# A change to a kernel

A Trainium2 kernel in Tile. Each change is traced through the code before it is run; then its result is given, and at the end why.

## The inputs

From the reference program:

~~~python
D_MODEL = 1024
BATCH = 1
SEQ = 1024
DEPTH = 2
HEAD_DIM = 64
SB_HEADS = 4
MLA_HEADS = 4
RWKV_HEADS = 8
SB_WIDTH = SB_HEADS * HEAD_DIM
MLA_WIDTH = MLA_HEADS * HEAD_DIM
RWKV_WIDTH = RWKV_HEADS * HEAD_DIM
MIX_WIDTH = SB_WIDTH + MLA_WIDTH + RWKV_WIDTH
MLA_Q_LORA = 192
MLA_KV_LORA = 128
MLA_NOPE_DIM = 64
MLA_ROPE_DIM = 32
MLA_V_DIM = HEAD_DIM
ROPE_THETA = 10000.0
RWKV_DECAY_LORA = 64
RWKV_AAA_LORA = 64
RWKV_GATE_LORA = 128
RWKV_GN_EPS = 64e-5
SB_COLS = 3 * SB_WIDTH
MLA_COLS = MLA_Q_LORA + MLA_KV_LORA + MLA_ROPE_DIM
RWKV_COLS = 3 * RWKV_WIDTH + RWKV_DECAY_LORA + RWKV_AAA_LORA + RWKV_GATE_LORA
IN_COLS = SB_COLS + MLA_COLS + RWKV_COLS
D_FF = 2816
CONV_WIDTH = 3
Q_BLOCK = 128
LN_EPS = 1e-5
RMS_EPS = 1e-6
DEEPNORM_ALPHA = (2 * DEPTH) ** 0.25
DEEPNORM_BETA = (8 * DEPTH) ** -0.25
kernel_name = "hymba_style_sb_mla_rwkv7_deepnorm_convffn"
_drawn_inputs = setup_inputs
def setup_inputs(seed: int = 0) -> dict:
    key = jax.random.key(seed)
    ks = iter(jax.random.split(key, 32))
    L = DEPTH
    def nrm(shape, scale):
        return jax.random.normal(next(ks), shape, jnp.float32) * scale
    def unif(shape, lo, hi):
        return jax.random.uniform(next(ks), shape, jnp.float32, lo, hi)
    return {
        "x": nrm((BATCH, SEQ, D_MODEL), 1.0),
        "w_in": nrm((L, D_MODEL, IN_COLS), D_MODEL ** -0.5),
        "mla_q_norm": 1.0 + nrm((L, MLA_Q_LORA), 0.02),
        "mla_w_uq": nrm((L, MLA_Q_LORA, MLA_HEADS * (MLA_NOPE_DIM + MLA_ROPE_DIM)), MLA_Q_LORA ** -0.5),
        "mla_kv_norm": 1.0 + nrm((L, MLA_KV_LORA), 0.02),
        "mla_w_ukv": nrm((L, MLA_KV_LORA, MLA_HEADS * (MLA_NOPE_DIM + MLA_V_DIM)), MLA_KV_LORA ** -0.5),
        "rwkv_mu": unif((L, RWKV_COLS), 0.0, 1.0),
        "rwkv_w0": unif((L, RWKV_WIDTH), -6.5, -1.5),
        "rwkv_w2": nrm((L, RWKV_DECAY_LORA, RWKV_WIDTH), 0.1),
        "rwkv_a0": nrm((L, RWKV_WIDTH), 0.1),
        "rwkv_a2": nrm((L, RWKV_AAA_LORA, RWKV_WIDTH), RWKV_AAA_LORA ** -0.5),
        "rwkv_g2": nrm((L, RWKV_GATE_LORA, RWKV_WIDTH), RWKV_GATE_LORA ** -0.5),
        "rwkv_k_k": 0.85 + nrm((L, RWKV_WIDTH), 0.05),
        "rwkv_k_a": 1.0 + nrm((L, RWKV_WIDTH), 0.05),
        "rwkv_r_k": nrm((L, RWKV_HEADS, HEAD_DIM), 0.1),
        "rwkv_gn_g": 1.0 + nrm((L, RWKV_WIDTH), 0.02),
        "rwkv_gn_b": nrm((L, RWKV_WIDTH), 0.02),
        "w_o": nrm((L, MIX_WIDTH, D_MODEL), MIX_WIDTH ** -0.5 * DEEPNORM_BETA),
        "ln1_g": 1.0 + nrm((L, D_MODEL), 0.02),
        "ln1_b": nrm((L, D_MODEL), 0.02),
        "ffn_w_up": nrm((L, D_MODEL, 2 * D_FF), D_MODEL ** -0.5),
        "ffn_conv_w": nrm((L, CONV_WIDTH, D_FF), CONV_WIDTH ** -0.5),
        "ffn_conv_b": nrm((L, D_FF), 0.02),
        "ffn_w_down": nrm((L, D_FF, D_MODEL), D_FF ** -0.5 * DEEPNORM_BETA),
        "ln2_g": 1.0 + nrm((L, D_MODEL), 0.02),
        "ln2_b": nrm((L, D_MODEL), 0.02),
    }
def setup_inputs(seed=0):
    import zlib
    import numpy as np
    out = dict(_drawn_inputs(seed))
    spreads = {}
    factors = {'mla_q_norm': 8.0,
     'mla_kv_norm': 8.0,
     'rwkv_w2': 8.0,
     'rwkv_a0': 7.674,
     'rwkv_k_k': 5.383,
     'rwkv_k_a': 5.048,
     'rwkv_gn_g': 8.0,
     'rwkv_gn_b': 8.0,
     'ffn_conv_b': 8.0}
    for name, (base, spread) in spreads.items():
        noise = np.random.default_rng([zlib.crc32(name.encode()), seed]).standard_normal(out[name].shape)
        drawn = base * np.exp(spread * noise) if base else spread * noise
        out[name] = __import__('jax').numpy.asarray(drawn.astype(out[name].dtype))
    for name, factor in factors.items():
        out[name] = (out[name] * factor).astype(out[name].dtype)
    return out
~~~

## The kernel

This version passes the check below. Parts that the changes do not touch are left out, as marked.

~~~python
import math
from contextlib import ExitStack
import numpy as np
import concourse.bass as bass
import concourse.tile as tile
from concourse import mybir
from concourse.masks import make_identity, make_causal_mask
F32 = mybir.dt.float32
F32R = mybir.dt.float32r
AF = mybir.ActivationFunctionType
ALU = mybir.AluOpType
AX = mybir.AxisListType
PSUM = bass.MemoryType.PSUM
DRAM = bass.MemoryType.DRAM
P = 128
S = 1024
D = 1024
L = 2
KT = D // P
NT = S // P
IN_COLS = 2912
SBQ, SBK, SBV = 0, 256, 512
CQ, CKV, KROPE = 768, 960, 1088
RW = 1120
RWKV_COLS = 1792
DFF = 2816
NF = DFF // P
C = 64
NCH = S // C
HC = NCH // 2
W2 = HC * C
ALPHA = (2 * L) ** 0.25
LN_EPS = 1e-5
RMS_EPS = 1e-6
GN_EPS = 64e-5
EC = math.exp(-0.5)
SPLIT_MLA = (0, 0)
SPLIT_STICK = (0, 4)
MLA_AHEAD = 4
STREAM_ORDER = (-3, 0, 0, 1)
Y_LAG = 2
PRIORITY = {
    "wload": 100,
    "x_transpose": 20,
    "ln_apply": -30,
    "mla_prep": -10,
    "av_store": 10,
    "rw_prep": 20,
    "rw_chain_q": 80,
    "w_transpose": -10,
    "rw_chain_y2": -60,
    "rw_chain_s": 40,
    "mix_load": -10,
}
def prioritized(f):
    off = PRIORITY[f.__name__]
    def g(self, *a, **kw):
        with self.tc.high_priority(offset=off):
            return f(self, *a, **kw)
    return g
class Body:
    def __init__(self, ctx, tc, a):
        self.ctx, self.tc, self.nc, self.a = ctx, tc, tc.nc, a
        self.n = 0
        self.ptags = {}
        self.rot = 0
        self.sq = 0
        self.sn = self.kn = 0
    def nm(self, s):
        self.n += 1
        return f"{s}_{self.n}"
    def pool(self, ctx, name, bufs=1, **kw):
        return ctx.enter_context(self.tc.tile_pool(name=self.nm(name), bufs=bufs, **kw))
    def t(self, pool, shape, tag, dt=F32, bufs=None):
        kw = {} if bufs is None else {"bufs": bufs}
        return pool.tile(shape, dt, tag=tag, name=self.nm(tag), **kw)
    def psum(self, ctx, **tags):
        ps = self.pool(ctx, "psum", space=PSUM)
        for t, (w, b) in tags.items():
            self.ptags[t] = (ps, w, b)
    def pst(self, tag):
        ps, w, b = self.ptags[tag]
        return self.t(ps, [P, w], "ps" + tag, bufs=b)
    def mm_ps(self):
        return self.pst("mm")
    def ps1(self):
        return self.pst("ps")
    def ps2(self):
        self.rot = (self.rot + 1) % 4
        return self.pst(("pa", "py", "pa", "pq")[self.rot])
    def constants(self):
        nc, ctx = self.nc, self.ctx
        self.cp = cp = self.pool(ctx, "const")
        self.dr = self.pool(ctx, "dram", space=DRAM)
        self.ident = self.t(cp, [P, P], "ident")
        make_identity(nc, self.ident)
        self.identr = self.t(cp, [P, P], "identr", F32R)
        nc.vector.tensor_copy(self.identr, self.ident)
        self.negm = self.t(cp, [P, P], "negm", F32R)
        with ExitStack() as c:
# ... lines 101 to 105 left out
        with ExitStack() as c:
# ... lines 107 to 110 left out
            nc.vector.tensor_copy(self.bonesr, b)
            nc.vector.scalar_tensor_tensor(self.cent, b, -1.0 / 64, self.ident, op0=ALU.mult, op1=ALU.add)
        self.ones = self.t(cp, [P, 1], "ones")
        nc.vector.memset(self.ones, 1.0)
# ... lines 115 to 126 left out
        pv = self.permr.rearrange("p (b h i) -> p b h i", h=2, i=16)
        iv = self.ident.rearrange("p (b h i) -> p b h i", h=2, i=16)
        nc.vector.tensor_copy(pv[:, :, 0, :], iv[:, :, 1, :])
        nc.vector.tensor_copy(pv[:, :, 1, :], iv[:, :, 0, :])
# ... lines 131 to 134 left out
    def params(self, l):
        nc, a, cp = self.nc, self.a, self.cp
        with ExitStack() as c:
# ... lines 138 to 142 left out
            for name, n in rows:
                src = a[name][l]
                if name == "rwkv_r_k":
                    src = src.rearrange("(r h) k -> r (h k)", h=2)
                else:
                    src = src.rearrange("(r p) -> r p", p=P)
                nc.sync.dma_start(r0[o : o + n, :], src)
# ... lines 150 to 159 left out
            pv = self.t(cp, [P, 2, P], f"pv{l}")
            for j, r in enumerate((r0, r1)):
                pt = self.ps1()
                nc.tensor.transpose(pt[:, :P], r, self.ident)
                nc.scalar.copy(pv[:, j, :], pt[:, :P])
            om = self.t(cp, [P, 30], f"om{l}")
            nc.vector.tensor_scalar(om[:, 0:14], pv[:, 0, 0:14], -1.0, 1.0, op0=ALU.mult, op1=ALU.add)
            ka, w0, a0 = off["rwkv_k_a"], off["rwkv_w0"], off["rwkv_a0"]
            nc.vector.tensor_scalar(om[:, 14:18], pv[:, 0, ka : ka + 4], -0.5, 1.0, op0=ALU.mult, op1=ALU.add)
            for d, o_ in ((18, ka), (22, w0), (26, a0)):
                nc.vector.tensor_scalar(om[:, d : d + 4], pv[:, 0, o_ : o_ + 4], 0.5, None, op0=ALU.mult)
        self.pv, self.off, self.om = pv, off, om
    def pp(self, name, i=0):
        c = self.off[name] + i
        return self.pv[:, 0, c : c + 1]
    def split(self, hi, lo, src, eng=None):
        self.nc.scalar.copy(hi, src)
        (eng or self.nc.vector).tensor_tensor(lo, src, hi.bitcast(F32), op=ALU.subtract)
    def mm3(self, out, lh, ll, rh, rl, start, stop):
        mm = self.nc.tensor.matmul
        mm(out, lh, rh, start=start, stop=False)
        mm(out, lh, rl, start=False, stop=False)
        mm(out, ll, rh, start=False, stop=stop)
    @prioritized
    def x_transpose(self, xt, i, tag="ps"):
        nc = self.nc
        for q in range(2):
            pt = self.pst(tag)
            for k in range(4):
                kk = 4 * q + k
                nc.tensor.transpose(pt[:, k * P : k * P + P], xt[:, kk * P : kk * P + P], self.ident)
            src = pt.rearrange("p (k t) -> p k t", t=P)
            sl = (slice(None), slice(4 * q, 4 * q + 4), slice(i * P, i * P + P))
            self.split(self.xTh[sl], self.xTl[sl], src)
    def new_xT(self, pool):
        self.xTh = self.t(pool, [P, KT, S], "xTh", F32R)
        self.xTl = self.t(pool, [P, KT, S], "xTl", F32R)
    def wtile(self, src, k=True, bufs=2):
        raw = self.t(self.wp, [P, S], "raw", bufs=2)
        hi = self.t(self.wp, [P, S], "whi" if k else "wdh", F32R, bufs=bufs)
        lo = self.t(self.wp, [P, S], "wlo" if k else "wdl", F32R, bufs=bufs)
        return raw, hi, lo
    @prioritized
    def wload(self, src, segs, eng=None):
        nc = self.nc
        raw, hi, lo = self.wtile(src)
        v = src.rearrange("(k p) c -> p k c", p=P)
        k3 = lambda t: t.rearrange("p (k c) -> p k c", c=P)
        o = 0
        for c0, n in segs:
            nc.sync.dma_start(k3(raw)[:, :, o : o + n], v[:, :, c0 : c0 + n])
            o += n
        self.split(hi, lo, raw, eng)
        return k3(hi), k3(lo)
    def proj_h(self, hi, lo, h):
        pt = self.mm_ps()
        s = slice(h * 512, h * 512 + 512)
        for k in range(KT):
            self.mm3(pt, hi[:, k, :], lo[:, k, :], self.xTh[:, k, s], self.xTl[:, k, s], k == 0, k == KT - 1)
        return pt
    def proj_copy(self, hi, lo, d):
        for h in range(2):
            self.nc.scalar.copy(d[:, h * 512 : h * 512 + 512], self.proj_h(hi, lo, h))
    def proj_T(self, hi, lo):
        pt = self.mm_ps()
        for h in range(2):
            s = slice(h * 512, h * 512 + 512)
            for k in range(KT):
                self.mm3(pt[:, s], hi[:, k, :], lo[:, k, :], self.xTh[:, k, s], self.xTl[:, k, s], k == 0, k == KT - 1)
        return pt
    def proj_sb(self, l, pool, step):
        nc, W = self.nc, self.a["w_in"][l]
        for j in range(2):
            for base, dst in ((SBQ, self.sqd), (SBK, self.skd)):
                hi, lo = self.wload(W, [(base + j * P, P)], nc.gpsimd)
                d = self.t(pool, [P, S], "pst", bufs=4)
                self.proj_copy(hi, lo, d)
                nc.sync.dma_start(dst[j], d)
                step(4)
        for j in range(2):
            hi, lo = self.wload(W, [(SBV + j * P, P)], nc.gpsimd)
            d = self.t(pool, [P, S], "pst", bufs=4)
            self.proj_copy(hi, lo, d)
            o = self.t(pool, [P, S], "pst", bufs=4)
            for q in range(2):
                pt = self.ps2()
                for i in range(4):
                    ii = 4 * q + i
                    nc.tensor.transpose(pt[:, i * P : i * P + P], d[:, ii * P : ii * P + P], self.ident)
                nc.vector.tensor_copy(o[:, q * 512 : q * 512 + 512], pt)
            step(4)
            nc.sync.dma_start(self.svd[j], o.rearrange("p (i v) -> p i v", v=P))
    def proj_mla(self, l, pool):
        nc, W = self.nc, self.a["w_in"][l]
        mc = []
        for j, segs in enumerate(([(CQ, P)], [(CQ + 128, 64), (KROPE, 64)], [(CKV, P)])):
            hi, lo = self.wload(W, segs)
            d = self.t(pool, [P, S], "pst", bufs=4)
            self.proj_copy(hi, lo, d)
            mc.append(d)
        return mc
    def proj_rw(self, l, j, pool, tag, eng=None):
        nc, W = self.nc, self.a["w_in"][l]
        hi, lo = self.wload(W, [(RW + j * P, P)], eng)
        d = self.t(pool, [P, S], tag, bufs=4 if tag == "pst" else 1)
        mu = self.pp("rwkv_mu", j)
        cl = self.t(self.cp, [P, 1], "shc", bufs=4)
        for h in range(2):
            o = h * 512
            ps = self.proj_h(hi, lo, h)
            nc.scalar.activation(d[:, o : o + 512], ps, AF.Identity, scale=self.om[:, j : j + 1])
            if h:
                nc.vector.tensor_tensor(d[:, o : o + 1], d[:, o : o + 1], cl, op=ALU.add)
            else:
                nc.vector.tensor_scalar(cl, ps[:, 511:512], mu, None, op0=ALU.mult)
            nc.vector.scalar_tensor_tensor(d[:, o + 1 : o + 512], ps[:, :511], mu, d[:, o + 1 : o + 512], op0=ALU.mult, op1=ALU.add)
        return d
    def attn_out(self, wt, nb, V, av):
        for j in range(nb):
            self.nc.tensor.matmul(av, V[:, j, :], wt[:, j, :], start=j == 0, stop=j == nb - 1)
    def pieces(self, LL):
        if LL <= 512:
            return [(0, LL)]
        n = 384 if LL == 640 else 512
        return [(0, n), (n, LL)]
    @prioritized
    def w_transpose(self, wt, w, nb, tag="av"):
        nc = self.nc
        for j0 in range(0, nb, 4):
            n = min(4, nb - j0)
            pt = self.pst(tag)
            for j in range(n):
                nc.tensor.transpose(pt[:, j * P : j * P + P], w[:, (j0 + j) * P : (j0 + j + 1) * P], self.ident)
            nc.scalar.copy(wt[:, j0 : j0 + n, :].rearrange("p a b -> p (a b)"), pt[:, : n * P])
        return wt
    def stick(self, wp, ip, hp):
        for pr in range(2):
            if hp == 0:
                self.sv = self.t(wp, [P, NT, P], "mv")
                self.nc.sync.dma_start(self.sv, self.svd[pr])
            V = self.sv
            qk = self.stick_qk(wp, pr, hp)
            for i in range(NT)[:: 1 - 2 * pr]:
                self.stick_block(i, pr, hp, qk, V, wp, ip)
                yield
    def stick_qk(self, wp, pr, hp):
        nc = self.nc
        rq, rk = (self.t(self.pp_, [P, S], "pst", bufs=4) for _ in range(2))
        hr = slice(hp * 64, hp * 64 + 64)
        for h in range(2):
            nc.sync.dma_start(rq[h * 64 : h * 64 + 64], self.sqd[pr][hr])
            nc.sync.dma_start(rk[h * 64 : h * 64 + 64], self.skd[pr][hr])
        q2, k2, kl = (self.t(wp, [P, S], f"{n}{hp}", F32R, bufs=1) for n in ("qh", "kh", "kl"))
        nc.scalar.copy(q2, rq)
        nc.scalar.copy(k2, rk)
        self.lo4(q2, rq, q2, slice(64, 128), SPLIT_STICK[pr])
        self.lo4(kl, rk, k2, slice(0, 128), SPLIT_STICK[pr])
        return q2, k2, kl
    def lo4(self, lo, src, hi, r, n):
        eng = self.nc.gpsimd if n else self.nc.vector
        w = S // max(n, 1)
        for o in range(0, S, w):
            s = slice(o, o + w)
            eng.tensor_tensor(lo[r, s], src[r, s], hi[r, s].bitcast(F32), op=ALU.subtract)
    def stick_block(self, i, pr, hp, qk, V, wp, ip):
        nc = self.nc
        mm = nc.tensor.matmul
        q2, k2, kl = qk
        nb, LL = i + 1, (i + 1) * P
        qs = slice(i * P, i * P + P)
        be = self.t(wp, [P, S], "mexp", bufs=3)
        n = self.sn = self.sn + 1
        self.kn += 1
        kp = self.kp3[self.kn % 3]
        for u, (a0, a1) in enumerate(self.pieces(LL)):
            self.sq = 1 - self.sq
            s = self.pst(("py", "pq")[self.sq])[:, : a1 - a0]
            mm(s, q2[:, qs], k2[:, a0:a1], start=True, stop=False)
            mm(s, q2[:, qs], kl[:, a0:a1], start=False, stop=True)
            nc.scalar.activation(be[:, a0:a1], s, AF.Tanh, scale=0.0625)
        self.stick_post(be, kp, i, LL, nb, n, V, hp, pr, wp)
    def stick_post(self, be, kp, i, LL, nb, n, V, hp, pr, wp):
        nc = self.nc
        dg = be[:, i * P : LL]
        nc.gpsimd.affine_select(out=dg, in_=dg, pattern=[[-1, P]], base=0, channel_multiplier=1, compare_op=ALU.is_gt, fill=-1.0)
        nc.vector.tensor_scalar(kp[:, : LL - 1], be[:, 1:LL], -0.5, 0.5, op0=ALU.mult, op1=ALU.add)
        kv = kp[:, : LL - 1][:, ::-1]
        nc.vector.tensor_tensor_scan(kv, kv, self.ones.to_broadcast([P, LL - 1]), 1.0, op0=ALU.mult, op1=ALU.mult)
        nc.vector.scalar_tensor_tensor(be[:, :LL], be[:, :LL], 1.0, kp[:, :LL], op0=ALU.add, op1=ALU.mult)
        wt = self.w_transpose(self.wt4[:, n % 6], be, nb, "pa")
        self.av_store(wt, nb, V, hp, self.mixd[pr], i, wp, "pa", 0.5)
    @prioritized
    def av_store(self, wt, nb, V, hp, dst, i, wp, tag, sc=1.0):
        nc = self.nc
        hr = slice(hp * 64, hp * 64 + 64)
        av = self.pst(tag)[:, :P]
        self.attn_out(wt, nb, V, av)
        ot = self.t(wp, [P, P], "avo", bufs=2)
        nc.scalar.mul(ot[hr], av[hr], sc)
        nc.sync.dma_start(dst[hr, i * P : i * P + P], ot[hr])
    def exact2(self, ps, st, src, tp, rows=slice(0, P)):
        hi, lo = (self.t(tp, [P, W2], n, F32R) for n in ("sh", "sl"))
        self.split(hi[rows], lo[rows], src)
        return lambda start, stop: (
            self.nc.tensor.matmul(ps, st, hi[rows], start=start, stop=False),
            self.nc.tensor.matmul(ps, st, lo[rows], start=False, stop=stop),
        )
    @prioritized
    def mla_prep(self, l, mc, kp, wp):
        nc, a = self.nc, self.a
        ip = self.ip
        wr = self.t(kp, [P, 1280], "wr")
        wh, wl = self.t(kp, [P, 1280], "wh", F32R), self.t(kp, [P, 1280], "wl", F32R)
        uq = a["mla_w_uq"][l].rearrange("k (h c) -> k h c", c=96)
        ukv = a["mla_w_ukv"][l].rearrange("k (h c) -> k h c", c=128)
        v4 = lambda t, o, n: t[:, o : o + n].rearrange("p (h c) -> p h c", h=4)
        nc.sync.dma_start(v4(wr, 0, 256), ukv[:, :, 0:64])
        nc.sync.dma_start(v4(wr, 256, 256), ukv[:, :, 64:128])
        for o, rows in ((512, slice(0, 128)), (896, slice(128, 192))):
            n = rows.stop - rows.start
            nc.sync.dma_start(v4(wr, o, 256)[:n], uq[rows, :, 0:64])
            nc.sync.dma_start(v4(wr, o + 256, 128)[:n], uq[rows, :, 64:96])
        self.split(wh[:, :896], wl[:, :896], wr[:, :896], nc.gpsimd)
        self.split(wh[0:64, 896:], wl[0:64, 896:], wr[0:64, 896:], nc.gpsimd)
        w = lambda o, n, r=P: (wh[:r, o : o + n], wl[:r, o : o + n])
        cos = self.t(kp, [P, S], "cos")
        sin = self.t(kp, [P, S], "sin")
# ... lines 387 to 389 left out
        A = self.t(ip, [P, 6, S], "Aa", F32R)
        mh, ml = [A[:, j] for j in range(3)], [A[:, 3 + j] for j in range(3)]
        def rms(js, n, gcol):
# ... lines 393 to 398 left out
            for s in halves:
                ps = self.ps2()
                for j, (q, rows) in enumerate(sqs):
                    self.exact2(ps, self.onesr[:rows, :], q[:rows, s], wp, slice(0, rows))(j == 0, j == len(sqs) - 1)
                nc.scalar.activation(r[:, s], ps, AF.Ln, scale=1.0 / n, bias=self.rmse)
            nc.scalar.activation(r, r, AF.Exp, scale=-0.5)
            for i, (j, rows) in enumerate(js):
                t = mc[j]
                nc.vector.scalar_tensor_tensor(t[:rows], t[:rows], self.pp(gcol, i)[:rows], r[:rows], op0=ALU.mult, op1=ALU.mult)
# ... lines 408 to 414 left out
        for s in halves:
            ps = self.ps2()
            self.mm3(ps, *w(768, 128), mh[0][:, s], ml[0][:, s], True, False)
            self.mm3(ps, *w(1152, 128, 64), mh[1][0:64, s], ml[1][0:64, s], False, True)
            nc.scalar.copy(qr[:, s], ps)
        for pr in range(2):
            for n, dst in (("q", self.mqd), ("k", self.mkd)):
                d = self.t(wp, [P, S], "mqk")
                for s in halves:
                    ps = self.ps2()
                    if n == "q":
                        self.mm3(ps, *w(512 + pr * P, P), mh[0][:, s], ml[0][:, s], True, False)
                        self.mm3(ps, *w(896 + pr * P, P, 64), mh[1][0:64, s], ml[1][0:64, s], False, True)
                        nc.scalar.copy(d[:, s], ps)
                    else:
                        self.mm3(ps, *w(pr * P, P), mh[2][:, s], ml[2][:, s], True, True)
                        nc.vector.tensor_copy(d[:, s], ps)
                for h in range(2):
                    nc.sync.dma_start(dst[2 * pr + h, 0:64, :], d[64 * h : 64 * h + 64, :])
        for s in halves:
            ps2 = self.ps2()
# ... lines 436 to 440 left out
        for i in range(0, NT, 2):
            V = self.t(wp, [P, 2, 256], "mvs")
            ps = self.ps2()
            for j in range(2):
                c = slice((i + j) * P, (i + j + 1) * P)
                self.mm3(ps[:, j * 256 : j * 256 + 256], mh[2][:, c], ml[2][:, c], *w(256, 256), True, True)
            nc.scalar.copy(V.rearrange("p i v -> p (i v)"), ps)
            for pr in range(2):
                nc.sync.dma_start(self.mvd[pr][:, i : i + 2], V[:, :, pr * P : pr * P + P])
        nc.vector.tensor_tensor(qr, qr, cos, op=ALU.mult)
        nc.vector.tensor_tensor(mc[1][rr], mc[1][rr], cos[rr], op=ALU.mult)
        nc.vector.tensor_tensor(qr, qr, t2, op=ALU.add)
        nc.vector.tensor_tensor(mc[1][rr], mc[1][rr], t3[rr], op=ALU.add)
        for h in range(4):
            nc.sync.dma_start(self.mqd[h, rr, :], qr[32 * h : 32 * h + 32])
            nc.sync.dma_start(self.mkd[h, rr, :], mc[1][rr])
    def mla(self, wp, hp):
        nc = self.nc
        r96 = slice(0, 96)
        for pr in range(2):
            if hp == 0:
                self.mv = self.t(wp, [P, NT, P], "mv")
                nc.sync.dma_start(self.mv, self.mvd[pr])
            V = self.mv
            rq, rk = (self.t(self.pp_, [P, S], "pst", bufs=4) for _ in range(2))
            nc.sync.dma_start(rq[r96], self.mqd[2 * pr + hp])
            nc.sync.dma_start(rk[r96], self.mkd[2 * pr + hp])
            qh, ql, kh, kl = (self.t(wp, [P, S], f"{n}{hp}", F32R, bufs=1) for n in ("qh", "ql", "kh", "kl"))
            eng = nc.gpsimd if pr else None
            for h, lo, r in ((kh, kl, rk), (qh, ql, rq)):
                nc.scalar.copy(h[r96], r[r96])
                self.lo4(lo, r, h, r96, SPLIT_MLA[pr])
            for i in range(NT)[:: 1 - 2 * pr]:
                self.mla_block(i, pr, hp, (qh[r96], ql[r96], kh[r96], kl[r96]), V, wp)
                yield
    def mla_block(self, i, pr, hp, qk, V, wp):
        nc = self.nc
        sc = 96 ** -0.5
        qh, ql, kh, kl = qk
        nb, LL = i + 1, (i + 1) * P
        qs = slice(i * P, i * P + P)
        st = self.t(wp, [P, 12], "mst", bufs=4)
        e = self.t(wp, [P, S], "mexp", bufs=3)
        pcs = self.pieces(LL)
        n = len(pcs)
        for u, (a0, a1) in enumerate(pcs):
            sp = self.pst("sc")
            s = sp[:, : a1 - a0]
            last = u == n - 1
            self.mm3(s, qh[:, qs], ql[:, qs], kh[:, a0:a1], kl[:, a0:a1], True, not last)
            if last:
                nc.tensor.matmul(sp[:, a1 - a0 - P : a1 - a0], self.identr, self.negm, start=False, stop=True)
            c = lambda o, u=u: st[:, o + u : o + u + 1]
            nc.vector.reduce_max(c(0), s, axis=AX.X)
            if u:
                nc.vector.tensor_scalar(c(2), c(0), -sc, st[:, 2:3], op0=ALU.mult, op1=ALU.min)
            else:
                nc.vector.tensor_scalar(c(2), c(0), -sc, None, op0=ALU.mult)
            nc.scalar.activation(e[:, a0:a1], s, AF.Exp, scale=sc, bias=c(2), accum_out=c(4))
        self.mla_post(st, e, pcs, n, nb, sc, pr, hp, i, V, wp)
    def mla_post(self, st, e, pcs, n, nb, sc, pr, hp, i, V, wp):
        nc = self.nc
        if n == 1:
            nc.vector.reciprocal(st[:, 6:7], st[:, 4:5])
        else:
            nc.scalar.activation(st[:, 7:8], st[:, 0:1], AF.Exp, scale=sc, bias=st[:, 3:4])
            nc.vector.scalar_tensor_tensor(st[:, 5:6], st[:, 4:5], st[:, 7:8], st[:, 5:6], op0=ALU.mult, op1=ALU.add)
            nc.vector.reciprocal(st[:, 6:7], st[:, 5:6])
        for u, (a0, a1) in enumerate(pcs):
            if u < n - 1:
                nc.vector.tensor_scalar(e[:, a0:a1], e[:, a0:a1], st[:, 7:8], st[:, 6:7], op0=ALU.mult, op1=ALU.mult)
            else:
                nc.vector.tensor_scalar(e[:, a0:a1], e[:, a0:a1], st[:, 6:7], None, op0=ALU.mult)
        self.sn += 1
        wt = self.w_transpose(self.wt4[:, self.sn % 6], e, nb)
        self.av_store(wt, nb, V, hp, self.mixd[2 + pr], i, wp, "av")
    def q2(self, tp):
        return self.t(tp, [P, W2], "q2", bufs=self.q2n)
    def q4(self, tp):
        return self.t(tp, [P, S], "q4", bufs=self.q4n)
    def bsum(self, ps, src, tp):
        hi, lo = (self.t(tp, [P, W2], "q2", F32R, bufs=self.q2n) for _ in range(2))
        self.split(hi, lo, src)
        self.nc.tensor.matmul(ps, self.bonesr, hi, start=True, stop=False)
        self.nc.tensor.matmul(ps, self.bonesr, lo, start=False, stop=True)
    @prioritized
    def rw_prep(self, ft, k, w2a2, tp):
        nc = self.nc
        fc = slice(ft * P, ft * P + P)
        om = self.om
        tw, ta = self.t(self.tpa, [P, S], "tw"), self.t(self.tpa, [P, S], "ta")
        kk = self.t(self.tpa, [P, S], "kk")
        halves = (slice(0, 512), slice(512, 1024))
        for rows, dst, o in ((slice(0, 64), tw, 22), (slice(64, 128), ta, 26)):
            for s in halves:
                ps = self.ps2()
                self.mm3(ps, w2a2[0][rows, fc], w2a2[1][rows, fc], self.lora[0][rows, s], self.lora[1][rows, s], True, True)
                nc.scalar.activation(dst[:, s], ps, AF.Tanh, scale=0.5, bias=om[:, o + ft : o + ft + 1])
        nc.scalar.activation(kk, k, AF.Square, scale=self.pp("rwkv_k_k", ft))
        for s in halves:
            ps = self.ps2()
            self.bsum(ps, kk[:, s], tp)
            nc.vector.tensor_scalar(kk[:, s], ps, 1e-12, None, op0=ALU.max)
# ... lines 544 to 547 left out
    def rw_stage1(self, ft, hf, rkv, prep, Aa, tp):
        nc = self.nc
        tk = slice(hf * W2, hf * W2 + W2)
        pr_, pk, pvv = (t[:, tk] for t in rkv)
        L_, av, kk = (t[:, tk] for t in prep)
        ps1 = self.ps2
        Vz = self.Vz[0]
# ... lines 555 to 557 left out
        G, iG = self.q2(tp), self.q2(tp)
        nc.vector.tensor_scalar(L_, L_, 1.0, None, op0=ALU.add)
        nc.vector.tensor_tensor_scan(L_, self.m01, L_, 0.0, op0=ALU.mult, op1=ALU.add)
        nc.scalar.activation(G, L_, AF.Exp, scale=-0.5 * EC)
        nc.scalar.activation(iG, L_, AF.Exp, scale=0.5 * EC)
        nc.gpsimd.tensor_copy(self.Gc[:, hf * HC : hf * HC + HC, ft], c3(G)[:, :, C - 1])
        AR = self.q4(tp).rearrange("p (a j e i) -> p a j e i", a=2, e=2, i=C)
        BK = self.q4(tp).rearrange("p (j e x i) -> p j e x i", e=2, x=2, i=C)
# ... lines 566 to 571 left out
        nc.sync.dma_start(self.ard[4 * hf : 4 * hf + 4, :, ft].rearrange("j p t -> p j t"), AR[:, 1].rearrange("p j e i -> p j (e i)"))
        nc.vector.scalar_tensor_tensor(kk, av, 1.0, kk, op0=ALU.add, op1=ALU.mult)
        for e in range(2):
            nc.vector.scalar_tensor_tensor(BK[:, :, 1 - e, 1 - e, :], kk4[:, :, e, :], 0.5, iG4[:, :, e, :], op0=ALU.mult, op1=ALU.mult)
        nc.scalar.activation(av, av, AF.Identity, scale=self.om[:, 18 + ft : 19 + ft], bias=self.om[:, 14 + ft : 15 + ft])
        nc.vector.tensor_tensor(av, av, pk, op=ALU.mult)
        for e in range(2):
            nc.vector.tensor_tensor(BK[:, :, 1 - e, e, :], pv4(av)[:, :, e, :], iG4[:, :, e, :], op=ALU.mult)
        nc.vector.scalar_tensor_tensor(av, pr_, self.pp("rwkv_r_k", ft), av, op0=ALU.mult, op1=ALU.mult)
        ps = ps1()
        self.bsum(ps, av, tp)
        bv = self.q2(tp)
        nc.vector.tensor_tensor(bv, ps, pvv, op=ALU.mult)
        nc.sync.dma_start(self.bvd[4 * hf : 4 * hf + 4, :, ft].rearrange("j p t -> p j t"), bv.rearrange("p (j t) -> p j t", t=P))
        flat = lambda t: t.rearrange("p a i -> p (a i)")
        for g in range(2):
            js = slice(2 * g, 2 * g + 2)
            RB = self.t(tp, [P, 2, 4, P], "RB", bufs=2)
            X = self.t(tp, [P, 2, 2, P], "X", bufs=2)
            pt = ps1()
            for q in range(2):
                j = 2 * g + q
                nc.tensor.transpose(pt[:, q * P : q * P + P], flat(AR[:, 0, j]), self.ident)
                nc.tensor.matmul(pt[:, (2 + q) * P : (3 + q) * P], pvv[:, j * P : j * P + P], self.cent, start=True, stop=True)
            pa = pt[:, 0:256].rearrange("p (q h k) -> p h q k", q=2, h=2)
            for h in range(2):
                nc.scalar.copy(X[:, h, :, h * C : h * C + C], pa[:, h])
            nc.scalar.copy(Vt[:, js, :], pt[:, 256:512].rearrange("p (q v) -> p q v", q=2))
            pb = ps1()
            for cc in range(4):
                nc.tensor.transpose(pb[:, cc * P : cc * P + P], flat(BK[:, 2 * g + cc // 2, cc % 2]), self.ident)
            pbv = pb.rearrange("p (c h k) -> p h c k", c=4, h=2)
            nc.scalar.copy(RB[:, :, :, C:P], pbv)
            for h in range(2):
                hr = slice(h * C, h * C + C)
                pA = ps1()
                for cc in range(4):
                    nc.tensor.matmul(pA[:, cc * P : cc * P + P], flat(BK[hr, 2 * g + cc // 2, cc % 2]), AR[hr, :, 2 * g + cc // 2, cc % 2, :], start=True, stop=True)
                pAv = pA.rearrange("p (c x) -> p c x", x=P)
                mk = self.maskA
# ... lines 612 to 614 left out
            for h in range(2):
                for q in range(2):
                    j = 2 * g + q
                    for e in range(2):
                        kr = slice(64 - 64 * e, 128 - 64 * e)
                        orow = slice(64 * e, 64 * e + 64)
                        nc.tensor.matmul(pkv[orow, h, q, :], Aa[kr, h, HC * hf + 2 * j + e, :], Vt[kr, j, h * C : h * C + C], start=True, stop=True)
            for h in range(2):
                nc.scalar.copy(X[:, h, :, C - h * C : P - h * C], pkv[:, h])
            gj = slice(4 * hf + 2 * g, 4 * hf + 2 * g + 2)
            RBv = RB.rearrange("p h (j e) x -> p h j (e x)", e=2)
# ... lines 626 to 632 left out
    def rw_inv(self, st, tp, Aa):
        nc = self.nc
        v32 = lambda t: t.rearrange("p (a b) -> p a b", b=32)
        LA = v32(self.t(tp, [P, S], "LA"))
        T = v32(self.t(tp, [P, S], "T"))
        pd = self.t(tp, [P, S], "pd")
        M = self.t(tp, [P, 16, 16], "M")
# ... lines 640 to 650 left out
        mul = lambda o, x, y: nc.vector.tensor_tensor(o, x, y, op=ALU.mult)
# ... lines 652 to 684 left out
        Z = Aa.rearrange("p h (j e) x -> p (h j) (e x)", e=2)
# ... lines 686 to 715 left out
    def rw_chain_state(self, kp):
        nc = self.nc
        self.S_ = []
        for b in range(4):
            s_ = self.t(kp, [P, 2, 2, C], f"S{b}")
            nc.gpsimd.memset(s_, 0.0)
            nc.gpsimd.tensor_copy(s_[64:128, :, 0, :], self.ident[64:128, None, 64:128].to_broadcast([64, 2, 64]))
            nc.gpsimd.tensor_copy(s_[0:64, :, 1, :], self.ident[0:64, None, 0:64].to_broadcast([64, 2, 64]))
            self.S_.append(s_)
# ... lines 725 to 741 left out
    def rw_chain_q(self, st, j, tp):
# ... lines 743 to 745 left out
        RB = self.t(self.tl, [P, 4, 2, P], "RBl", bufs=2)
        PS = self.t(self.tl, [P, 4, 2, P], "PSl", bufs=2)
# ... lines 748 to 753 left out
        QC = self.t(tp, [P, 2, 2, 2, P], "QC", bufs=2)
# ... lines 755 to 790 left out
    def rw_chain_y1(self, pY, tp):
        nc = self.nc
        yq = self.t(tp, [P, 4, C], "yq")
        vs = self.t(tp, [P, 4], "vs", bufs=Y_LAG + 1)
        py4 = pY.rearrange("p f h v -> p (f h) v")
        ys = self.t(tp, [P, 4, C], "ys", bufs=Y_LAG + 1)
        nc.scalar.copy(ys, py4)
        nc.scalar.activation(yq, ys, AF.Square)
        nc.vector.tensor_reduce(vs, yq, axis=AX.X, op=ALU.add)
        nc.vector.tensor_scalar(vs, vs, 1.0 / C, GN_EPS, op0=ALU.mult, op1=ALU.add)
        nc.gpsimd.tensor_tensor(vs, vs, self.mhalf[:, 0:4], op=ALU.pow)
        return ys, vs
# ... lines 803 to 825 left out
        st = self.t(tp, [P, 2, 6], "lst")
# ... lines 827 to 839 left out
    def bcast(self, pool, src, tag):
        t = self.t(pool, [P, D], tag)
        self.nc.sync.dma_start(t, src[None, :].to_broadcast([P, D]))
        return t
    @prioritized
    def mix_load(self, i):
        s = slice(i * P, i * P + P)
        k3 = lambda t: t.rearrange("p (k c) -> p k c", c=P)
        mr, mh, ml = (k3(t) for t in self.wtile(None))
        self.nc.sync.dma_start(mr, self.mixd.rearrange("k p t -> p k t")[:, :, s])
        self.split(mh, ml, mr)
        return mh, ml
    def oproj(self, l, wr, nxt, side, cm, other, xsrc, co, cx):
        nc, a = self.nc, self.a
        with cm:
# ... lines 855 to 887 left out
            W = a["ffn_w_up"][l]
# ... lines 889 to 895 left out
        return pre
    def proj_half(self, pt, w, h):
        s = slice(h * 512, h * 512 + 512)
        for k in range(KT):
            self.mm3(pt[:, s], w[0][:, k, :], w[1][:, k, :], self.xTh[:, k, s], self.xTl[:, k, s], k == 0, k == KT - 1)
    def wo_load(self, l, k):
        if k in (0, 1, 6, 7):
            t = self.t(self.wp, [P, D], "raw", bufs=2)
        else:
            t = self.t(self.pp_, [P, D], "pst", bufs=4)
        self.nc.sync.dma_start(t, self.a["w_o"][l][k * P : k * P + P, :])
        return t
    def ffn(self, l, side, pre):
        nc, a = self.nc, self.a
        W, Wd = a["ffn_w_up"][l], a["ffn_w_down"][l]
        with ExitStack() as c:
# ... lines 912 to 921 left out
            for f in range(NF):
# ... lines 923 to 950 left out
                G = len(group)
                if G < (4 if last else 2):
                    continue
                for i in range(NT):
# ... lines 955 to 964 left out
                    if last:
                        o = y[:, i, :]
                        self.ln_apply(o, o, gb, bb, tp)
                        for h in range(2) if i == NT - 1 else (slice(0, D),):
                            hs = slice(h * 512, h * 512 + 512) if i == NT - 1 else h
                            nc.sync.dma_start(dst[s, hs], o[:, hs])
                        outs.append((o, i))
                        if l < L - 1 and (i >= 2 or i == NT - 1):
# ... lines 973 to 977 left out
    def phase_a(self, l, side, other, lp, co, cc):
        nc, a = self.nc, self.a
        c2 = ExitStack()
        ip = self.ip = self.pool(co, "rwi", side=other)
        pp = self.pp_ = self.pool(co, "pst", side=other)
        with ExitStack() as c:
            kp = self.pool(c, "mlak", side=other)
# ... lines 985 to 989 left out
        self.q2n, self.q4n = 5, 2
        d = self.proj_rw(l, 12, pp, "pst")
        nc.scalar.activation(d[0:64, :], d[0:64, :], AF.Tanh)
        self.lora = [self.t(tpa, [P, S], f"lora{i}", F32R) for i in range(2)]
# ... lines 994 to 1006 left out
        def step(n):
            for _ in range(n):
                if inv is not None:
                    next(inv, None)
        for ft in range(4):
            eng = nc.gpsimd if ft else None
            k = self.proj_rw(l, 4 + ft, pp, "pst", eng)
            step(6)
            prep = self.rw_prep(ft, k, w2a2, tp)
            r = self.proj_rw(l, ft, pp, "pst", eng)
            step(6)
            v = self.proj_rw(l, 8 + ft, pp, "pst", eng)
            step(99)
            u = (0, 2, 4, 2)[ft]
# ... lines 1021 to 1034 left out
        for _ in ch:
# ... lines 1036 to 1038 left out
        def cstep(n):
            next(ch, None)
        self.proj_sb(l, pp, cstep)
        for _ in ch:
            pass
    def run(self):
# ... lines 1045 to 1047 left out
        self.xd = dd("xd", [S, D])
        self.mixd = dd("mixd", [KT, P, S])
        self.mqd, self.mkd = dd("mqd", [4, 96, S]), dd("mkd", [4, 96, S])
        self.mvd, self.svd = dd("mvd", [2, P, NT, P]), dd("svd", [2, P, NT, P])
# ... lines 1052 to 1057 left out
        self.wp = self.pool(self.ctx, "wst")
# ... lines 1059 to 1069 left out
            for l in range(L):
                self.params(l)
                self.prm.append((self.pv, self.off, self.om))
        for l in range(L):
            side, other = sides[l % 2], sides[1 - l % 2]
            self.pv, self.off, self.om = self.prm[l]
            xsrc = a["x"] if l == 0 else self.xd
            co, cp = ExitStack(), ExitStack()
            lp = self.pool(co, "gc", side=other)
            self.Gc = self.t(lp, [P, NCH, 4], "Gc")
            self.psum(cp, pa=(512, 2), py=(512, 1), pq=(512, 1))
            with ExitStack() as c:
                self.psum(c, mm=(512, 3))
                self.psum(c, pi=(512, 1))
                cc = ExitStack()
                self.phase_a(l, side, other, lp, co, cc)
            cx.close()
            cm = ExitStack()
            self.wq = self.pool(cm, "wq", side=side)
            with ExitStack() as c:
                self.psum(c, sc=(512, 2), av=(512, 2))
                aw = self.pool(c, "attn", bufs=2, side=side)
                ms = [self.mla(aw, hp) for hp in range(2)]
                self.wt4 = self.t(self.ip, [P, 6, NT, P], "Aa")
                self.kp3 = [self.t(self.ip, [P, S], n) for n in ("LA", "T", "pd")]
                for t in self.kp3:
                    nc.gpsimd.memset(t, 0.0)
                for _ in range(MLA_AHEAD):
                    next(ms[0])
                cc.close()
                self.w0h = self.t(self.wq, [P, 2, D], "w0h", F32R)
                self.w0l = self.t(self.wq, [P, 2, D], "w0l", F32R)
                aw3 = self.pool(c, "attn3", bufs=2, side=other)
                st = [self.stick(aw3, self.ip, hp) for hp in range(2)]
                seq = sorted([(t + o, n, g) for n, (g, o) in enumerate(zip((ms[0], st[0], ms[1], st[1]), STREAM_ORDER)) for t in range(17)], key=lambda x: x[:2])
                for _, _, g in seq:
                    next(g, None)
                nxt = self.mix_load(NT - 1)
                wr = [self.wo_load(l, k) for k in range(6)]
                for k in range(2):
                    self.split(self.w0h[:, k], self.w0l[:, k], wr[k], nc.gpsimd)
            cp.close()
            with ExitStack() as c:
                self.psum(c, ps=(512, 2), mt=(512, 2))
                self.psum(c, mm=(S, 2))
                cx = ExitStack()
                pre = self.oproj(l, wr, nxt, side, cm, other, xsrc, co, cx)
                self.ffn(l, side, pre)
        cx.close()
_INS = ['x', 'w_in', 'mla_q_norm', 'mla_w_uq', 'mla_kv_norm', 'mla_w_ukv', 'rwkv_mu', 'rwkv_w0', 'rwkv_w2', 'rwkv_a0', 'rwkv_a2',
        'rwkv_g2', 'rwkv_k_k', 'rwkv_k_a', 'rwkv_r_k', 'rwkv_gn_g', 'rwkv_gn_b', 'w_o', 'ln1_g', 'ln1_b', 'ffn_w_up', 'ffn_conv_w',
        'ffn_conv_b', 'ffn_w_down', 'ln2_g', 'ln2_b']
def rope_consts():
    inv = (1.0 / (np.float32(10000.0) ** (np.arange(0, 32, 2, dtype=np.float32) / np.float32(32)))).astype(np.float32)
    ang = (np.arange(S, dtype=np.float32)[None, :] * inv[:, None]).astype(np.float32)
    c, s = np.cos(ang).astype(np.float32), np.sin(ang).astype(np.float32)
    return np.tile(np.concatenate([c, c]), (4, 1)), np.tile(np.concatenate([-s, s]), (4, 1))
def build(tc, a):
    with ExitStack() as ctx:
        Body(ctx, tc, a).run()
def kernel(**inputs):
# ... lines 1131 to 1136 left out
    for n, v in named.items():
        arrays[f"in_{n}_dram"] = v
        a[n] = nc.dram_tensor(f"in_{n}_dram", v.shape, mybir.dt.from_np(v.dtype), kind="ExternalInput").ap()
    a["x"] = a["x"][0]
    out = nc.dram_tensor("out_0_dram", (1, S, D), F32, kind="ExternalOutput").ap()
# ... lines 1142 to 1147 left out
~~~

## The check

Each version is built for the chip and then run in the instruction-level simulator with its race detector on. The run must end, and the outputs must be finite and agree with the reference within bounds. A version can fail by a data race, a semaphore race, a deadlock, NaN or inf, wrong values, a read of memory that it has not written, or a refusal by the build. The simulator fills memory that was never written with NaN and refuses most reads of bytes that still belong to an earlier tile. Tile gives a tile its slot at its first write; tiles of one tag take their slots in the order in which the code first writes them, while other ready work may be reordered; a deadlock over slots is found when the kernel is built.

## Change 1, to the kernel above

~~~diff
--- before.py
+++ after.py
@@ -44,7 +44,8 @@
     "x_transpose": 20,
     "ln_apply": -30,
     "mla_prep": -10,
-    "av_store": 10,
+    "stick_out": 10,
+    "mla_out": 10,
     "rw_prep": 20,
     "rw_chain_q": 80,
     "w_transpose": -10,
@@ -66,6 +67,7 @@
         self.rot = 0
         self.sq = 0
         self.sn = self.kn = 0
+        self.pairs = {}
     def nm(self, s):
         self.n += 1
         return f"{s}_{self.n}"
@@ -274,9 +276,15 @@
                 nc.vector.tensor_scalar(cl, ps[:, 511:512], mu, None, op0=ALU.mult)
             nc.vector.scalar_tensor_tensor(d[:, o + 1 : o + 512], ps[:, :511], mu, d[:, o + 1 : o + 512], op0=ALU.mult, op1=ALU.add)
         return d
-    def attn_out(self, wt, nb, V, av):
-        for j in range(nb):
-            self.nc.tensor.matmul(av, V[:, j, :], wt[:, j, :], start=j == 0, stop=j == nb - 1)
+    def attn_out(self, wt, bnds, V, hp, av):
+        hc = slice(hp * 64, hp * 64 + 64)
+        last = None
+        for u, (b0, b1) in enumerate(bnds):
+            for j in range(b0, b1):
+                m = self.nc.tensor.matmul(av[:, u * 64 : u * 64 + 64], wt[:, j, :], V[:, j, hc], start=j == b0, stop=j == b1 - 1)
+                if last is not None and j == b0:
+                    self.tc.add_manual_dep(m.ins, last.ins.name, mybir.DependencyInfo(mybir.DependencyClass.NoSync, mybir.DependencyReason.DATA), reason="one accumulation at a time in a bank")
+                last = m
     def pieces(self, LL):
         if LL <= 512:
             return [(0, LL)]
@@ -347,16 +355,30 @@
         nc.vector.tensor_tensor_scan(kv, kv, self.ones.to_broadcast([P, LL - 1]), 1.0, op0=ALU.mult, op1=ALU.mult)
         nc.vector.scalar_tensor_tensor(be[:, :LL], be[:, :LL], 1.0, kp[:, :LL], op0=ALU.add, op1=ALU.mult)
         wt = self.w_transpose(self.wt4[:, n % 6], be, nb, "pa")
-        self.av_store(wt, nb, V, hp, self.mixd[pr], i, wp, "pa", 0.5)
+        self.stick_out(wt, nb, V, hp, pr, i, wp)
     @prioritized
-    def av_store(self, wt, nb, V, hp, dst, i, wp, tag, sc=1.0):
-        nc = self.nc
-        hr = slice(hp * 64, hp * 64 + 64)
-        av = self.pst(tag)[:, :P]
-        self.attn_out(wt, nb, V, av)
-        ot = self.t(wp, [P, P], "avo", bufs=2)
-        nc.scalar.mul(ot[hr], av[hr], sc)
-        nc.sync.dma_start(dst[hr, i * P : i * P + P], ot[hr])
+    def stick_out(self, wt, nb, V, hp, pr, i, wp):
+        av = self.pst("pa")
+        self.attn_out(wt, [(0, nb)], V, hp, av)
+        ot = self.pair_tile(("s", pr, i), wp)
+        self.nc.scalar.mul(ot[:, hp * 64 : hp * 64 + 64], av[:, 0:64], 0.5)
+        self.pair_store(("s", pr, i), self.mixd[pr], i, wp, "pa")
+    def pair_tile(self, key, wp):
+        if key not in self.pairs:
+            self.pairs[key] = [self.t(wp, [P, P], "avo", bufs=3), 0]
+        return self.pairs[key][0]
+    def pair_store(self, key, dst, i, wp, tag):
+        nc = self.nc
+        pair = self.pairs[key]
+        pair[1] += 1
+        if pair[1] < 2:
+            return
+        del self.pairs[key]
+        pt = self.pst(tag)[:, :P]
+        nc.tensor.transpose(pt, pair[0], self.ident)
+        o = self.t(wp, [P, P], "avt", bufs=2)
+        nc.scalar.copy(o, pt)
+        nc.sync.dma_start(dst[:, i * P : i * P + P], o)
     def exact2(self, ps, st, src, tp, rows=slice(0, P)):
         hi, lo = (self.t(tp, [P, W2], n, F32R) for n in ("sh", "sl"))
         self.split(hi[rows], lo[rows], src)
@@ -499,21 +521,27 @@
             nc.scalar.activation(e[:, a0:a1], s, AF.Exp, scale=sc, bias=c(2), accum_out=c(4))
         self.mla_post(st, e, pcs, n, nb, sc, pr, hp, i, V, wp)
     def mla_post(self, st, e, pcs, n, nb, sc, pr, hp, i, V, wp):
-        nc = self.nc
+        self.sn += 1
+        wt = self.w_transpose(self.wt4[:, self.sn % 6], e, nb)
+        self.mla_out(wt, st, pcs, n, sc, V, pr, hp, i, wp)
+    @prioritized
+    def mla_out(self, wt, st, pcs, n, sc, V, pr, hp, i, wp):
+        nc = self.nc
+        av = self.pst("av")
+        self.attn_out(wt, [(a0 // P, a1 // P) for a0, a1 in pcs], V, hp, av)
+        ot = self.pair_tile(("m", pr, i), wp)
+        hc = slice(hp * 64, hp * 64 + 64)
         if n == 1:
             nc.vector.reciprocal(st[:, 6:7], st[:, 4:5])
+            nc.scalar.mul(ot[:, hc], av[:, 0:64], st[:, 6:7])
         else:
             nc.scalar.activation(st[:, 7:8], st[:, 0:1], AF.Exp, scale=sc, bias=st[:, 3:4])
             nc.vector.scalar_tensor_tensor(st[:, 5:6], st[:, 4:5], st[:, 7:8], st[:, 5:6], op0=ALU.mult, op1=ALU.add)
             nc.vector.reciprocal(st[:, 6:7], st[:, 5:6])
-        for u, (a0, a1) in enumerate(pcs):
-            if u < n - 1:
-                nc.vector.tensor_scalar(e[:, a0:a1], e[:, a0:a1], st[:, 7:8], st[:, 6:7], op0=ALU.mult, op1=ALU.mult)
-            else:
-                nc.vector.tensor_scalar(e[:, a0:a1], e[:, a0:a1], st[:, 6:7], None, op0=ALU.mult)
-        self.sn += 1
-        wt = self.w_transpose(self.wt4[:, self.sn % 6], e, nb)
-        self.av_store(wt, nb, V, hp, self.mixd[2 + pr], i, wp, "av")
+            nc.vector.tensor_tensor(st[:, 7:8], st[:, 7:8], st[:, 6:7], op=ALU.mult)
+            nc.scalar.mul(ot[:, hc], av[:, 64:128], st[:, 6:7])
+            nc.vector.scalar_tensor_tensor(ot[:, hc], av[:, 0:64], st[:, 7:8], ot[:, hc], op0=ALU.mult, op1=ALU.add)
+        self.pair_store(("m", pr, i), self.mixd[2 + pr], i, wp, "av")
     def q2(self, tp):
         return self.t(tp, [P, W2], "q2", bufs=self.q2n)
     def q4(self, tp):
~~~

### Trace

1. The diff, hunk by hunk.
 - PRIORITY: "av_store" goes; "stick_out" and "mla_out" come at 10.
 - `__init__`: a Python dict `self.pairs`.
 - `attn_out`: operands swap, `wt[:, j, :]` is stationary and `V[:, j, hc]` moving; output is `av[:, u*64 : u*64+64]`, one accumulation group per piece, with a manual NoSync edge between groups.
 - `stick_post`/`stick_out`: writes half of a pair tile, tag "avo", now bufs=3, in pool `aw3`.
 - `pair_tile`/`pair_store`: the tile is kept until both heads have written it, then it is transposed through `self.pst(tag)`, copied to "avt" (bufs=2) and stored to all 128 rows of `mixd`.
 - `mla_post`/`mla_out`: the weights `e` are no longer normalised; the scaling moves to the output, on `st` columns 5 to 7; tags "av" (PSUM), "avo" and "avt" in pool `aw`.

2. Priority names. `prioritized` reads `PRIORITY[f.__name__]` for `stick_out`, `mla_out` and `w_transpose`; all three are keys. `av_store` has no caller left in the printed lines: both calls were replaced.

3. Shapes of the new matmul. `wt[:, j, :]` holds the transposed weights: keys on partitions, 128 queries in the free dimension. `V[:, j, hc]` holds 128 keys by 64 columns. lhsT.T @ rhs gives [128 queries, 64], which matches `av[:, 0:64]`. Operands are F32 on both sides, start at partition 0, and the output fits one bank. Legal.

4. Do two groups in one bank spoil each other? For LL=1024, pieces are (0,512),(512,1024), so bounds (0,4),(4,8). Group 0 writes columns 0..63 with start at j=0 and stop at j=3; group 1 starts at j=4 in columns 64..127. The Trainium skill's PSUM page says `first_mm` clears bits over the bank and leaves data. Group 0 has no later matmul once group 1 starts, provided the order holds; `add_manual_dep(m.ins, last.ins.name, ...)` is added at `j == b0` for u=1. The intent needs group 1's first matmul after group 0's last. The signature names the first argument `from_inst`, so its direction deserves a look: if the edge meant the reverse, it would oppose code order. The printed lines do not settle this. For LL=640 pieces are (0,384),(384,640), bounds (0,3),(3,5); all are multiples of 128. For LL ≤ 512 there is only u=0, so `j == b0` with `last` not None never occurs and no edge is added.

5. Is the moved normalisation the same arithmetic? With n=2, c(0) at u=0 is st0, c(2) is st2 = -sc·max0; at u=1, st3 = min(-sc·max1, st2). Piece 0 was exponentiated with st2, piece 1 with st3, sums in st4 and st5. st7 = exp(sc·st0 + st3) rescales piece 0; st5 = st4·st7 + st5; st6 = 1/st5; then st7 becomes st7·st6. `ot = av[:,64:128]·st6`, then plus `av[:,0:64]·st7`. That equals the old weighting. With n=1, st6 = 1/st4. The VectorE instruction has one PSUM tensor input (`av`) and one SBUF tensor input (`ot`), allowed.

6. Output layout. The pair tile is [query, hp·64+d]; its transpose is [hp·64+d, query], which is what `mixd` rows held before (`dst[hr, i*P:...]`). Both halves are written before `pair[1]` reaches 2. Keys ("m", pr, i) and ("s", pr, i) are distinct, and each head visits each once per layer.

7. How many pair tiles are open at once? An "avo" slot stays taken until its last accessor, the transpose in `pair_store`, which the second head alone issues.
 - Stick: offsets are 0 for st[0] and 1 for st[1]. At time 0, st[0] writes pair 0. At time 1, st[0] opens pair 1 and then st[1] closes pair 0. At time 8 the first head opens pair (1,7) before the second closes (0,7). At most 2 are open, under bufs=3. This closes.
 - MLA: `for _ in range(MLA_AHEAD): next(ms[0])` issues hp=0 blocks i=0,1,2,3 before anything of ms[1]. `STREAM_ORDER` gives ms[0] offset -3, so times -3,-2,-1 issue blocks 4,5,6, and time 0 issues block 7 before st[0] and ms[1]. The first `mla_out` with hp=1 comes after eight hp=0 blocks. Eight "avo" tiles are opened before the first closes; the pool has 3 slots.

8. Can the scheduler get around this by running ms[1] block 0 early? First writes of one tag stay in code order. Blocks 0,1,2 take the three "avo" slots. Block 3's `nc.scalar.mul(ot[:, hc], av[:, 0:64], st[:, 6:7])` needs a fourth, which is freed only by the transpose of pair 0, and that needs ms[1] block 0's write to `ot[:, 64:128]`.
 - That write needs an "av" bank for ms[1] block 0's `w_transpose` and for its output. The tag has `av=(512, 2)`.
 - Order in tag "av": block 3 transpose (1 tile), block 3 output; block 4 transposes (2 tiles, nb=5), block 4 output; block 5 transposes, and so on, then ms[1] block 0.
 - Block 3's output bank is written and its reader `mul` is stuck, so the bank is held. Block 4's transposes pass one at a time through the other bank; then block 4's output (two groups) takes it and its readers wait on the "avo" tile of pair 4. Both banks are held.
 - Block 5's first transpose needs an "av" bank: none is free. ms[1] block 0's tiles are later in the same tag, so they cannot overtake.
 The cycle is: avo tile 3 → transpose of pair 0 → ms[1] block 0 → "av" bank → block 3's `mul` → avo tile 3.

9. Does anything loosen that cycle? A different head's "avo" order does not help: even without the bank limit, ms[1] block 0 must write only the existing pair 0 tile, but it cannot get its PSUM tile. `high_priority(offset=10)` shifts priority and not slot order. `mst` has bufs=4 and its `st` tiles of blocks 3 and up are held by the waiting scale steps too: blocks 3,4,5,6 fill them and block 7 and ms[1] block 0 wait, a second independent block. The old `av_store` wrote and stored its "avo" tile within one block, so the eight-block lead never met a limit.

10. Remaining places. `self.mv` in ms[1] is taken at time 0, before ms[0] reaches pr=1 at time 1, and at time 8 it holds pr=1's tile; this holds. SBUF growth is one "avo" slot and two "avt" slots of 512 bytes per pool, 1.5 KiB each, about 3 KiB together; the total cannot be formed, as allocations in other pools are left out.

11. Weighing. The slot cycle of steps 7 and 8 rests on printed constants (MLA_AHEAD 4, offset -3, bufs=3, av 2) and holds on every schedule. The direction of the manual edge is only possible trouble and would also show as a cycle. The forecast is a deadlock over slots found when the kernel is built, before any value is computed.

Verdict before the run: it deadlocks (chance of passing: 3 in 100).

### Result

The version deadlocked.

~~~text
DeadlockException: Deadlock detected!
Tile avo_856_5046 (needed by I-5048, InstActivation from kernel.py::536) is waiting for a slot of tag 'avo' of pool 'attn_821' (bufs=3); all of that tag's slots are held by avo_838_4980, avo_844_5000, avo_850_5022.
Tile psav_872_5113 (needed by I-5114, InstMatmult from kernel.py::300) is waiting for a slot of tag 'psav' of pool 'psum_820' (bufs=2); all of that tag's slots are held by psav_855_5041, psav_866_5083.
Tile mst_884_5180 (needed by I-5186, InstTensorReduce from kernel.py::516) is waiting for a slot of tag 'mst' of pool 'attn_821' (bufs=4); all of that tag's slots are held by mst_851_5025, mst_860_5057, mst_868_5096, mst_876_5137.
Tile pssc_911_5272 (needed by I-5273, InstMatmult from kernel.py::182) is waiting for a slot of tag 'pssc' of pool 'psum_820' (bufs=2); all of that tag's slots are held by pssc_886_5182, pssc_887_5189.
Tile mexp_988_5586 (needed by I-5590, InstActivation from kernel.py::347) is waiting for a slot of tag 'mexp' of pool 'attn3_859' (bufs=3); all of that tag's slots are held by mexp_948_5408, mexp_962_5473, mexp_974_5521.
Tile pspy_1015_5704 (needed by I-5705, InstMatmult from kernel.py::345) is waiting for a slot of tag 'pspy' of pool 'psum_79' (bufs=1); all of that tag's slots are held by pspy_989_5587.
Tile pspq_1016_5708 (needed by I-5709, InstMatmult from kernel.py::345) is waiting for a slot of tag 'pspq' of pool 'psum_79' (bufs=1); all of that tag's slots are held by pspq_1001_5639.
Tile qh0_1135_6261 (needed by I-6264, InstTensorCopy from kernel.py::321) is waiting for a slot of tag 'qh0' of pool 'attn3_859' (bufs=1); all of that tag's slots are held by qh0_895_5233.
Tile kh0_1136_6262 (needed by I-6265, InstTensorCopy from kernel.py::322) is waiting for a slot of tag 'kh0' of pool 'attn3_859' (bufs=1); all of that tag's slots are held by kh0_896_5234.
[cut]
~~~

## Trying a fix

Steps 7 and 8 found it. `avo_856_5046` needs a fourth slot while `avo_838_4980`, `avo_844_5000` and `avo_850_5022` stay open; `psav_855_5041` and `psav_866_5083` block `psav_872_5113`. MLA needs eight pair slots; copying the transpose back into its pair limits the added space.

~~~diff
--- before.py
+++ after.py
@@ -366,5 +366,5 @@
     def pair_tile(self, key, wp):
         if key not in self.pairs:
-            self.pairs[key] = [self.t(wp, [P, P], "avo", bufs=3), 0]
+            self.pairs[key] = [self.t(wp, [P, P], "avo", bufs=8 if key[0] == "m" else 3), 0]
         return self.pairs[key][0]
     def pair_store(self, key, dst, i, wp, tag):
@@ -377,7 +377,6 @@
         pt = self.pst(tag)[:, :P]
         nc.tensor.transpose(pt, pair[0], self.ident)
-        o = self.t(wp, [P, P], "avt", bufs=2)
-        nc.scalar.copy(o, pt)
-        nc.sync.dma_start(dst[:, i * P : i * P + P], o)
+        nc.scalar.copy(pair[0], pt)
+        nc.sync.dma_start(dst[:, i * P : i * P + P], pair[0])
     def exact2(self, ps, st, src, tp, rows=slice(0, P)):
         hi, lo = (self.t(tp, [P, W2], n, F32R) for n in ("sh", "sl"))
~~~

MLA blocks 0 to 7 open eight pairs; the second head closes pair 0 before block 8 opens, so eight slots suffice. Stick has at most two of three open. The copy follows the transpose through `pt`, and the store holds the slot to its end. Against the failed version, `attn` grows by 1.5 KiB and `attn3` shrinks by 1 KiB. Space in left-out pools, and values that the deadlock hid, remain the risks. Chance of passing: 83 in 100.

The patched version passed the check.

The run confirms that the slots and the SBUF space suffice and the values agree; the patched version was not run on a chip. The patch cures the fault. It gives up the separate `avt` buffer: a pair's slot now waits for its store. "MLA needs eight pair slots" is too strong: eight are opened before one closes, but with seven, by the same count and not by a run, only block 7's output would be stalled when `ms[1]` block 0 comes, leaving an `av` bank free for it. The in-place copy was not tested alone.

## Why change 1 failed

The deciding rule is that slots of one tag are taken in code order; it comes from the stated check. A pair opened by one head can be closed only by the other, so the lead of the first head counts against `bufs`. The first kernel had the same lead, but `av_store` wrote and stored its tile within one block, so no slot waited for the second head.

On a chip. The build stops while the instructions are being ordered, so no program exists and nothing reaches a chip.

The trace in hindsight. Steps 7 and 8 decided it: eight pairs against three slots, then the two `av` banks. Step 9's `mst` count is confirmed by `mst_851`, `mst_860`, `mst_868` and `mst_876`.

Step 9 is unclear in "even without the bank limit, ms[1] block 0 must write only the existing pair 0 tile, but it cannot get its PSUM tile": with the bank limit lifted no `av` slot would be missing, and what would still stop that block is the `mst` limit.

Step 4's doubt about the manual edge is settled for the check: the patched version keeps the edge and passes. Step 10 could not form the space total; the passing build shows that the patched version fits.

To carry over. When a change makes a tile live until a second generator has written it, count from the prefetch loop and the stream offsets how many such tiles the first generator opens before the second closes one. Compare that with `bufs`, then follow which PSUM and statistics slots the stalled blocks keep.
